# A change to a kernel

A Trainium2 kernel in Tile for eight cores. Each change is traced through the code before it is run; then its result is given, and at the end why.

## The inputs

From the reference program:

~~~python
D_MODEL = 2048
BATCH = 1
SEQ = 512
DEPTH = 1
MIX_WIDTH = D_MODEL
ATTN_WIDTH = MIX_WIDTH // 2
LRU_WIDTH = MIX_WIDTH - ATTN_WIDTH
HEAD_DIM = 128
N_ATTN_HEADS = ATTN_WIDTH // HEAD_DIM
N_LRU_BLOCKS = 8
LRU_BLOCK = LRU_WIDTH // N_LRU_BLOCKS
CONV_WIDTH = 4
LRU_C = 8.0
Q_BLOCK = 128
D_FF = -(-8 * D_MODEL // (3 * 256)) * 256
IN_WIDTH = 3 * ATTN_WIDTH + 2 * LRU_WIDTH
RMS_EPS = 1e-6
kernel_name = "hymba_stickbreak_rglru_swiglu_sandwich"
_drawn_inputs = setup_float32
def setup_float32(seed: int = 0) -> dict:
    key = jax.random.key(0)
    ks = jax.random.split(key, 20)
    f32 = jnp.float32
    def normal(k, shape, fan_in):
        return jax.random.normal(k, shape, f32) * (fan_in ** -0.5)
    def gain(k, shape):
        return 1.0 + 0.02 * jax.random.normal(k, shape, f32)
    def small(k, shape):
        return 0.01 * jax.random.normal(k, shape, f32)
    x = jax.random.normal(ks[0], (BATCH, SEQ, D_MODEL), f32)
    u = jax.random.uniform(ks[10], (DEPTH, LRU_WIDTH), f32, 0.9, 0.999)
    a0 = u ** (1.0 / LRU_C)
    lru_lambda = jnp.log(a0) - jnp.log1p(-a0)
    return {
        "x": x,
        "pre_mix_norm": gain(ks[1], (DEPTH, D_MODEL)),
        "post_mix_norm": gain(ks[2], (DEPTH, D_MODEL)),
        "pre_ffn_norm": gain(ks[3], (DEPTH, D_MODEL)),
        "post_ffn_norm": gain(ks[4], (DEPTH, D_MODEL)),
        "w_in": normal(ks[5], (DEPTH, D_MODEL, IN_WIDTH), D_MODEL),
        "conv_w": normal(ks[6], (DEPTH, CONV_WIDTH, LRU_WIDTH), CONV_WIDTH),
        "conv_b": small(ks[7], (DEPTH, LRU_WIDTH)),
        "w_rgate": normal(ks[8], (DEPTH, N_LRU_BLOCKS, LRU_BLOCK, LRU_BLOCK), LRU_BLOCK),
        "b_rgate": small(ks[9], (DEPTH, LRU_WIDTH)),
        "w_igate": normal(ks[11], (DEPTH, N_LRU_BLOCKS, LRU_BLOCK, LRU_BLOCK), LRU_BLOCK),
        "b_igate": small(ks[12], (DEPTH, LRU_WIDTH)),
        "lru_lambda": lru_lambda,
        "attn_out_norm": gain(ks[13], (DEPTH, ATTN_WIDTH)),
        "lru_out_norm": gain(ks[14], (DEPTH, LRU_WIDTH)),
        "w_out": normal(ks[15], (DEPTH, MIX_WIDTH, D_MODEL), MIX_WIDTH),
        "w_ffn_gate": normal(ks[16], (DEPTH, D_MODEL, D_FF), D_MODEL),
        "w_ffn_up": normal(ks[17], (DEPTH, D_MODEL, D_FF), D_MODEL),
        "w_ffn_down": normal(ks[18], (DEPTH, D_FF, D_MODEL), D_FF),
    }
def setup_float32(seed=0):
    import zlib
    import numpy as np
    out = dict(_drawn_inputs(seed))
    spreads = {}
    factors = {'post_mix_norm': 3.351,
     'pre_ffn_norm': 3.552,
     'post_ffn_norm': 17.421,
     'b_rgate': 26.828,
     'b_igate': 8.0,
     'attn_out_norm': 15.42,
     'lru_out_norm': 16.86}
    for name, (base, spread) in spreads.items():
        noise = np.random.default_rng([zlib.crc32(name.encode()), seed]).standard_normal(out[name].shape)
        drawn = base * np.exp(spread * noise) if base else spread * noise
        out[name] = __import__('jax').numpy.asarray(drawn.astype(out[name].dtype))
    for name, factor in factors.items():
        out[name] = (out[name] * factor).astype(out[name].dtype)
    return out
def setup_inputs():
    return {k: jnp.asarray(v).astype(jnp.bfloat16) for k, v in setup_float32(0).items()}
~~~

## The kernel

This version passes the check below. Parts that the changes do not touch are left out, as marked.

~~~python
import concourse.bass as bass
from concourse import mybir
from contextlib import ExitStack
BF = mybir.dt.bfloat16
F32 = mybir.dt.float32
I32 = mybir.dt.int32
ACT = mybir.ActivationFunctionType
ALU = mybir.AluOpType
AX = mybir.AxisListType.X
ALL = ("core_a", "core_b", "hbm")
GROUPS = [list(range(8))]
EPS = 1e-6
GELU_K = 0.7978845608028654
def input_shard_spec():
    return {
        "w_out": (None, None, ALL),
        "w_ffn_gate": (None, None, ALL),
        "w_ffn_up": (None, None, ALL),
        "w_ffn_down": (None, None, ALL),
        "conv_w": (None, None, ALL),
        "conv_b": (None, ALL),
        "w_rgate": (None, ALL, None, None),
# ... lines 23 to 31 left out
def kernel(tc, ins, outs):
# ... lines 33 to 36 left out
    V = nc.vector
    S = nc.scalar
    PE = nc.tensor
    SP = nc.sync
    def hold(later, earlier, why):
        tc.add_manual_dep(later.ins, earlier.ins.name,
                          mybir.DependencyInfo(mybir.DependencyClass.Sync, mybir.DependencyReason.DATA), reason=why)
    with ExitStack() as top:
        top.enter_context(tc.manual_schedule())
        P = top.enter_context(tc.sbuf_pool(name="perm", bufs=1))
        w_gu = P.tile([128, 16, 1408], BF, name="w_gu")
        XT = [P.tile([128, 8, 516], BF, name=f"XT{h}") for h in range(2)]
        x1m = P.tile([128, 4, 256], BF, name="x1m")
        xcol = P.tile([128, 4, 256], BF, name="xcol")
        Y = [P.tile([128, 8, 520], BF, name=f"Y{h}") for h in range(2)]
        M = [P.tile([128, 8, 524], BF, name=f"M{h}") for h in range(2)]
        mgd = P.tile([128, 4, 256], BF, name="mgd")
        g1bc = P.tile([128, 256], BF, name="g1bc")
        g3bc = P.tile([128, 256], BF, name="g3bc")
        gpre = P.tile([128, 16], F32, name="gpre")
        vec = P.tile([128, 10], F32, name="vec")
        gffn = P.tile([128, 18], F32, name="gffn")
        ident = P.tile([128, 128], BF, name="ident")
        identf = P.tile([128, 128], F32, name="identf")
        onesf = P.tile([128, 128], F32, name="onesf")
        ones1 = P.tile([128, 1], BF, name="ones1")
        onesb = P.tile([128, 128], BF, name="onesb")
        sxx = P.tile([128, 4], F32, name="sxx")
        halfc = P.tile([128, 8], F32, name="halfc")
        epsc = P.tile([128, 1], F32, name="epsc")
        tiny = P.tile([128, 1], F32, name="tiny")
        R1 = P.tile([128, 256], BF, name="R1")
        R2 = [P.tile([128, 256], F32, name=f"R2_{h}") for h in range(2)]
        r1 = [P.tile([128, 2], F32, name=f"r1_{h}") for h in range(2)]
        hmsg = P.tile([128, 5, 256], BF, name="hmsg0")
        hmix = [P.tile([64, 256], BF, name=f"hmix{h}") for h in range(2)]
        PS = top.enter_context(tc.psum_pool(name="ps", bufs=1))
        def acc(name, shape=(128, 256), dt=F32):
            return PS.tile(list(shape), dt, name=name, tag="acc", bufs=5)
        def tpb(name, shape, dt=BF):
            return PS.tile(list(shape), dt, name=name, tag="tp", bufs=3)
        ph1 = ExitStack()
        A = ph1.enter_context(tc.sbuf_pool(name="phaseA", bufs=1))
        w_out_sb = [A.tile([128, 8, 256], BF, name=f"w_out{i}") for i in range(2)]
        wing = {n: A.tile([128, 16, 128], BF, name=f"w_{n}") for n in "xgqkv"}
        gidx = {"q": 0, "k": 1, "v": 2, "x": 3, "g": 4}
        xg = [A.tile([128, 16, 256], BF, name=f"xg{h}") for h in range(2)]
        msgX = [A.tile([128, 516], BF, name=f"msgX{h}") for h in range(2)]
        Rbc = A.tile([128, 512], F32, name="Rbc")
        negones = A.tile([128, 128], BF, name="negones")
        Ltri = A.tile([128, 128], BF, name="Ltri")
        zeros = A.tile([128, 128], BF, name="zeros")
        maskT = A.tile([128, 128], BF, name="maskT")
        rcol = A.tile([128, 4], F32, name="rcol")
        hb = A.tile([128, 2], F32, name="hb")
        la = A.tile([128, 4], F32, name="la")
        c4 = A.tile([128, 2], F32, name="c4")
        dcw = A.tile([128, 4, 128], BF, name="dcw")
        wr = A.tile([128, 128], BF, name="wr")
        wi = A.tile([128, 128], BF, name="wi")
        rowA = A.tile([16, 128], BF, name="rowA")
        rowB = A.tile([10, 128], BF, name="rowB")
        rowC = A.tile([18, 128], BF, name="rowC")
        qT = A.tile([128, 512], BF, name="qT")
        kT = A.tile([128, 512], BF, name="kT")
        vt = A.tile([128, 4, 128], BF, name="vt")
        xl = A.tile([128, 3 + 512], BF, name="xl")
        ph0 = ExitStack()
        cc = ph0.enter_context(tc.collective(replica_groups=GROUPS, shared_outs=[t[:] for t in (*XT, *Y, *M)], sems=6))
        sX, sY, sM = cc.sems[0:2], cc.sems[2:4], cc.sems[4:6]
# ... lines 107 to 109 left out
        S.dma_start(out=rowA[:], in_=ins["pre_mix_norm"][0, :].rearrange("(k p) -> k p", p=128))
        S.dma_start(out=rowB[7:8, :], in_=ins["lru_lambda"][0:1, :])
        S.dma_start(out=rowB[0:4, :], in_=ins["conv_w"][0, :, :])
# ... lines 113 to 134 left out
        T = ph1.enter_context(tc.sbuf_pool(name="temps", bufs=1))
        def load_w(n, after=None):
# ... lines 137 to 140 left out
        def load_wo(i, after=None):
            d = SP.dma_start(out=w_out_sb[i][:], in_=ins["w_out"][0, i * 1024:(i + 1) * 1024, :].rearrange("(k p) f -> p k f", p=128))
            if after is not None:
                hold(d, after, "load behind an exchange")
        pieces = [("w_ffn_gate", 0, 320, 0), ("w_ffn_up", 256, 448, 320), ("w_ffn_up", 0, 256, 512),
                  ("w_ffn_gate", 320, 704, 768), ("w_ffn_up", 448, 704, 1152)]
        def load_gu(p, k0, k1, after=None):
            n, a, b, o = pieces[p]
            d = SP.dma_start(out=w_gu[:, k0:k1, o:o + b - a],
                             in_=ins[n][0, k0 * 128:k1 * 128, a:b].rearrange("(k p) f -> p k f", p=128))
            if after is not None:
                hold(d, after, "load behind an exchange")
# ... lines 153 to 159 left out
        def hs(h):
            return slice(h * 256, (h + 1) * 256)
        def rsqrt_pool(dst, src, n):
            g.tensor_tensor(out=dst, in0=src, in1=halfc[:, 0:n], op=ALU.pow)
        def rows_to_cols(row, n, dst):
            ps = tpb("rows", (128, n))
            PE.transpose(ps[:], row[0:n, :], ident[0:n, 0:n])
            V.tensor_copy(dst[:, 0:n], ps[:])
# ... lines 168 to 182 left out
        def warm(n):
            wp = tpb("warm", (128, 512), F32)
            for _ in range(n):
                PE.matmul(wp[:], onesb[:], onesb[:].unsqueeze(1).to_broadcast([128, 4, 128]), start=True, stop=True)
        xtp = {}
        def x_transpose(h):
            xtp[h] = tpb("xtp", (128, 2, 256))
            for t in range(2):
                for j in range(2):
                    PE.transpose(xtp[h][:, j, t * 128:(t + 1) * 128], xcol[:, 2 * h + t, j * 128:(j + 1) * 128], ident[:])
        def x_send(h):
            d = V.tensor_copy(msgX[h][:, 0:512], xtp[h][:].rearrange("p j f -> p (j f)"))
            cc.remote_dma_broadcast_einops(XT[h][:].bitcast(I32), msgX[h][:].bitcast(I32), remote_sem=sX[h], repeat="R p f -> S p R f")
            return d
        def x_t(h, kt):
            return XT[h][:, kt // 2, (kt % 2) * 256:(kt % 2) * 256 + 256]
        def x_gain(h, k0, k1, every=3):
            for kt in range(k0, k1):
                if kt % every == every - 1:
                    S.activation(out=xg[h][:, kt, :], in_=x_t(h, kt), func=ACT.Copy, scale=gpre[:, kt:kt + 1])
                else:
                    V.tensor_scalar(out=xg[h][:, kt, :], in0=x_t(h, kt), scalar1=gpre[:, kt:kt + 1], scalar2=None, op0=ALU.mult)
        def x_ffn_gain(h, kts, act=False):
            for kt in kts:
                if act:
                    S.activation(out=x_t(h, kt), in_=x_t(h, kt), func=ACT.Copy, scale=gffn[:, kt:kt + 1])
                else:
                    V.tensor_scalar(out=x_t(h, kt), in0=x_t(h, kt), scalar1=gffn[:, kt:kt + 1], scalar2=None, op0=ALU.mult)
        dgx = {}
        def row_scale(h, part):
            c = slice(2 * h, 2 * h + 2)
            if part == 0:
                V.tensor_reduce(out=sxx[:, c], in_=XT[h][:, :, 512:516].bitcast(F32).rearrange("p r f -> p f r"), axis=AX, op=ALU.add)
                S.activation(out=rcol[:, c], in_=sxx[:, c], func=ACT.Ln, scale=1.0 / 2048, bias=epsc[:])
                S.activation(out=rcol[:, c], in_=rcol[:, c], func=ACT.Exp, scale=-0.5)
            elif part == 1:
                dgx[h] = T.tile([128, 2, 128], F32, name="dgx")
                for t in range(2):
                    V.tensor_scalar(out=dgx[h][:, t, :], in0=identf[:], scalar1=rcol[:, 2 * h + t:2 * h + t + 1], scalar2=None, op0=ALU.mult)
            else:
                psr = tpb("psr", (128, 256), F32)
                PE.matmul(psr[:], onesf[:], dgx[h][:].rearrange("p t f -> p (t f)"), start=True, stop=True)
                V.tensor_copy(Rbc[:, hs(h)], psr[:])
        def project(n, h, ps=None, k0=0, k1=16):
            if ps is None:
                ps = acc(f"p{n}{h}")
            for kt in range(k0, k1):
                PE.matmul(ps[:], wing[n][:, kt, :], xg[h][:, kt, :], start=kt == 0, stop=kt == 15)
            return ps
        def evac_x(h, ps):
            V.tensor_tensor(out=xl[:, 3 + h * 256:3 + (h + 1) * 256], in0=ps[:], in1=Rbc[:, hs(h)], op=ALU.mult)
        def evac_q(h, ps):
            V.scalar_tensor_tensor(out=qT[:, hs(h)], in0=ps[:], scalar=128.0 ** -0.5, in1=Rbc[:, hs(h)], op0=ALU.mult, op1=ALU.mult)
        def evac_k(h, ps):
            V.tensor_tensor(out=kT[:, hs(h)], in0=ps[:], in1=Rbc[:, hs(h)], op=ALU.mult)
        def project_v(h):
            ps = acc(f"pv{h}", (128, 2, 128))
            for t in range(2):
                for kt in range(16):
                    PE.matmul(ps[:, t, :], xg[h][:, kt, t * 128:(t + 1) * 128], wing["v"][:, kt, :], start=kt == 0, stop=kt == 15)
            return ps
        def evac_v(h, ps):
            for t in range(2):
                V.tensor_scalar(out=vt[:, 2 * h + t, :], in0=ps[:, t, :], scalar1=rcol[:, 2 * h + t:2 * h + t + 1], scalar2=None, op0=ALU.mult)
        def ltile(name, dt=F32, bufs=1):
            return T.tile([128, 256], dt, name=name, tag=name, bufs=bufs)
        def conv(h):
            ps = acc("conv")
            for k in range(4):
                PE.matmul(ps[:], dcw[:, k, :], xl[:, k + h * 256:k + h * 256 + 256], start=k == 0, stop=k == 3)
            xc = ltile("xc", BF)
            V.tensor_scalar(out=xc[:], in0=ps[:], scalar1=convb, scalar2=None, op0=ALU.add)
            return xc
        def gates_mm(xc):
            gr = acc("gr")
            PE.matmul(gr[:], wr[:], xc[:], start=True, stop=True)
            gi = acc("gi")
            PE.matmul(gi[:], wi[:], xc[:], start=True, stop=True)
            return gr, gi
        def gates_act(gr, gi, xc):
            tr, ti, av, th, a2 = ltile("tr"), ltile("ti"), ltile("av"), ltile("th"), ltile("a2")
            S.activation(out=tr[:], in_=gr[:], func=ACT.Tanh, scale=0.5, bias=hb[:, 0:1])
            S.activation(out=ti[:], in_=gi[:], func=ACT.Tanh, scale=0.5, bias=hb[:, 1:2])
            S.activation(out=a2[:], in_=tr[:], func=ACT.Exp, scale=c4[:, 1:2], bias=c4[:, 1:2])
            S.activation(out=th[:], in_=tr[:], func=ACT.Tanh, scale=c4[:, 0:1], bias=c4[:, 0:1])
            S.activation(out=av[:], in_=tr[:], func=ACT.Exp, scale=c4[:, 0:1], bias=c4[:, 0:1])
            return av, th, ti, a2
        def gates_v(th, ti, a2, xc):
            V.scalar_tensor_tensor(out=th[:], in0=a2[:], scalar=1.0, in1=th[:], op0=ALU.add, op1=ALU.mult)
            V.scalar_tensor_tensor(out=ti[:], in0=ti[:], scalar=1.0, in1=xc[:], op0=ALU.add, op1=ALU.mult)
        def gelu_in(h, ps):
            gl, g3 = ltile("gl"), ltile("g3")
            V.tensor_tensor(out=gl[:], in0=ps[:], in1=Rbc[:, hs(h)], op=ALU.mult)
            S.activation(out=g3[:], in_=gl[:], func=ACT.Square)
            return gl, g3
        def gelu_u(gl, g3):
            V.scalar_tensor_tensor(out=g3[:], in0=g3[:], scalar=1.0 / 0.044715, in1=gl[:], op0=ALU.add, op1=ALU.mult)
            V.tensor_scalar(out=g3[:], in0=g3[:], scalar1=-80.0 / (2 * 0.044715 * GELU_K), scalar2=None, op0=ALU.max)
        def gelu_act(gl, g3):
            S.activation(out=g3[:], in_=g3[:], func=ACT.Exp, scale=-2.0 * 0.044715 * GELU_K)
            S.activation(out=g3[:], in_=g3[:], func=ACT.Ln, bias=1.0)
            S.activation(out=g3[:], in_=g3[:], func=ACT.Exp, scale=-1.0)
            V.tensor_tensor(out=gl[:], in0=g3[:], in1=gl[:], op=ALU.mult)
        hst = {}
        def scan_act(th):
            S.activation(out=th[:], in_=th[:], func=ACT.Ln, scale=-1.0, bias=tiny[:])
            S.activation(out=th[:], in_=th[:], func=ACT.Exp, scale=0.5)
        def scan_v(h, av, th, ti):
            V.scalar_tensor_tensor(out=ti[:], in0=ti[:], scalar=0.5, in1=th[:], op0=ALU.mult, op1=ALU.mult)
            hst[h] = ltile("hst", bufs=2)
            V.tensor_tensor_scan(out=hst[h][:], data0=av[:], data1=ti[:], initial=0.0 if h == 0 else hst[0][:, 255:256],
                                 op0=ALU.mult, op1=ALU.add)
        def lru_out(h, gl):
            yl = ltile("yl", bufs=2)
            V.tensor_tensor(out=yl[:], in0=hst[h][:], in1=gl[:], op=ALU.mult)
            return yl
# ... lines 299 to 302 left out
        NCOL = [[384], [512, 384]]
        def scores(h, b):
            z = tpb(f"z{h}{b}", (128, 512), F32)
            for kb, q0, q1, c0 in lay[h][b]:
                diag = q0 == kb * 128
                PE.matmul(z[:, c0:c0 + q1 - q0], kT[:, kb * 128:(kb + 1) * 128], qT[:, q0:q1], start=True, stop=not diag)
                if diag:
                    PE.matmul(z[:, c0:c0 + 128], ident[:], maskT[:], start=False, stop=True)
            return z
        def softplus(h, b, z, pool):
            n = NCOL[h][b]
            az = pool.tile([128, n], F32, name=f"az{h}{b}")
            S.activation(out=az[:], in_=z[:, 0:n], func=ACT.Abs)
            S.activation(out=az[:], in_=az[:], func=ACT.Exp, scale=-1.0)
            S.activation(out=az[:], in_=az[:], func=ACT.Ln, bias=1.0)
            return az
        def logs(h, b, z, az, pool):
            n = NCOL[h][b]
            sp = pool.tile([128, n], BF, name=f"sp{h}{b}")
            lb = pool.tile([128, n], F32, name=f"lb{h}{b}")
            V.scalar_tensor_tensor(out=sp[:], in0=z[:, 0:n], scalar=0.0, in1=az[:], op0=ALU.max, op1=ALU.add)
            V.scalar_tensor_tensor(out=lb[:], in0=z[:, 0:n], scalar=0.0, in1=az[:], op0=ALU.min, op1=ALU.subtract)
            return sp, lb
        def suffix(h, b, sps):
            s = tpb(f"s{h}{b}", (128, 512), F32)
            flat = [(bb, e) for bb in range(len(lay[h])) for e in lay[h][bb]]
            for kb, q0, q1, c0 in lay[h][b]:
                later = [(bb, e) for bb, e in flat if e[0] > kb]
                PE.matmul(s[:, c0:c0 + q1 - q0], Ltri[:], sps[b][:, c0:c0 + q1 - q0], start=True, stop=not later)
                for j, (bb, (jb, p0, p1, d0)) in enumerate(later):
                    PE.matmul(s[:, c0 + p0 - q0:c0 + q1 - q0], negones[:], sps[bb][:, d0:d0 + p1 - p0],
                              start=False, stop=j == len(later) - 1)
            return s
        def weights(h, b, s, lb, pool):
            n = NCOL[h][b]
            W = pool.tile([128, n], BF, name=f"W{h}{b}")
            V.tensor_tensor(out=lb[:], in0=s[:, 0:n], in1=lb[:], op=ALU.add)
            S.activation(out=W[:], in_=lb[:], func=ACT.Exp)
            return W
        def attn_out(h, Ws):
            yps = acc(f"y{h}")
            flat = [(b, e) for b in range(len(lay[h])) for e in lay[h][b]]
            for i, (b, (kb, q0, q1, c0)) in enumerate(flat):
                PE.matmul(yps[:, q0 - h * 256:q1 - h * 256], vt[:, kb, :], Ws[b][:, c0:c0 + q1 - q0],
                          start=i == 0, stop=i == len(flat) - 1)
            return yps
        msgY = [T.tile([128, 520], BF, name=f"msgY{h}") for h in range(2)]
        msgM = [T.tile([128, 524], BF, name=f"msgM{h}") for h in range(2)]
        sqt = {}
        def lru_msg(h, yl):
            sqt[h] = T.tile([128, 2, 256], BF, name="sq", bufs=2)
            S.activation(out=sqt[h][:, 1, :], in_=yl[:], func=ACT.Square)
            V.tensor_scalar(out=msgY[h][:, 256:512], in0=yl[:], scalar1=glr, scalar2=None, op0=ALU.mult)
        def attn_msg(h, yps):
            S.activation(out=sqt[h][:, 0, :], in_=yps[:], func=ACT.Square)
            V.tensor_scalar(out=msgY[h][:, 0:256], in0=yps[:], scalar1=gat, scalar2=None, op0=ALU.mult)
        def attn_send(h):
            sps = tpb("sps", (128, 4), F32)
            for t in range(2):
                for br in (1, 0):
                    PE.matmul(sps[:, 2 * t + br:2 * t + br + 1], sqt[h][:, br, t * 128:(t + 1) * 128], ones1[:], start=True, stop=True)
            d = V.tensor_copy(msgY[h][:, 512:520].bitcast(F32), sps[:])
            cc.remote_dma_broadcast_einops(Y[h][:].bitcast(I32), msgY[h][:].bitcast(I32), remote_sem=sY[h], repeat="R p f -> S p R f")
            return d
        def branch_rstd(h):
            st = T.tile([128, 4], F32, name="st", bufs=2)
            r = V.tensor_reduce(out=st[:], in_=Y[h][:, :, 512:520].bitcast(F32).rearrange("p r f -> p f r"), axis=AX, op=ALU.add)
            V.tensor_scalar(out=st[:], in0=st[:], scalar1=1.0 / 1024, scalar2=EPS, op0=ALU.mult, op1=ALU.add)
            g.tensor_tensor(out=st[:], in0=st[:], in1=halfc[:, 0:4], op=ALU.pow)
            return st, r
        def mix_mm(h, t):
            mps = acc(f"m{h}{t}", (128, 512))
            for br in (1, 0):
                for r in range(8):
                    PE.matmul(mps[:, br * 256:(br + 1) * 256], Y[h][:, r, br * 256 + t * 128:br * 256 + (t + 1) * 128],
                              w_out_sb[br][:, r, :], start=r == 0, stop=r == 7)
            return mps
        def mix_stats(h, t, mps, st):
            mst = msgM[h][:, 512:524].bitcast(F32)
            ma = ltile("ma", bufs=2)
            S.activation(out=ma[:], in_=mps[:, 0:256], func=ACT.Copy, scale=st[:, 2 * t:2 * t + 1])
            m = ltile("m", bufs=2)
            V.scalar_tensor_tensor(out=m[:], in0=mps[:, 256:512], scalar=st[:, 2 * t + 1:2 * t + 2], in1=ma[:], op0=ALU.mult, op1=ALU.add)
            mg = mgd[:, 2 * h + t, :]
            V.tensor_tensor(out=mg, in0=m[:], in1=g1bc[:], op=ALU.mult)
            j1 = ltile("junk", BF, bufs=3)
            S.activation(out=j1[:], in_=m[:], func=ACT.Square, accum_out=mst[:, t:t + 1])
            j2 = ltile("junk", BF, bufs=3)
            S.activation(out=j2[:], in_=mg, func=ACT.Square, accum_out=mst[:, 4 + t:5 + t])
            j3 = ltile("junk", BF, bufs=3)
            V.scalar_tensor_tensor(out=j3[:], in0=mg, scalar=1.0, in1=xcol[:, 2 * h + t, :], op0=ALU.mult, op1=ALU.mult,
                                   accum_out=mst[:, 2 + t:3 + t])
        def mix_send(h):
            mtp = tpb("mtp", (128, 2, 256))
            for t in range(2):
                for j in range(2):
                    PE.transpose(mtp[:, j, t * 128:(t + 1) * 128], mgd[:, 2 * h + t, j * 128:(j + 1) * 128], ident[:])
            for j in range(2):
                d = V.tensor_scalar(out=msgM[h][:, j * 256:(j + 1) * 256], in0=mtp[:, j, :], scalar1=g2own[:, j:j + 1], scalar2=None, op0=ALU.mult)
            cc.remote_dma_broadcast_einops(M[h][:].bitcast(I32), msgM[h][:].bitcast(I32), remote_sem=sM[h], repeat="R p f -> S p R f")
            return d
        s3t = {}
        def ffn_scale1(h):
            s3 = P.tile([128, 6], F32, name="s3", tag="s3", bufs=2)
            s3t[h] = s3
            first = V.tensor_reduce(out=s3[:], in_=M[h][:, :, 512:524].bitcast(F32).rearrange("p r f -> p f r"), axis=AX, op=ALU.add)
            u = P.tile([128, 4], F32, name="u", tag="u", bufs=2)
            V.tensor_scalar(out=u[:, 0:2], in0=s3[:, 0:2], scalar1=1.0 / 2048, scalar2=EPS, op0=ALU.mult, op1=ALU.add)
            g.tensor_tensor(out=r1[h][:], in0=u[:, 0:2], in1=halfc[:, 0:2], op=ALU.pow)
            return first
        def ffn_scale1b(h):
            dg = P.tile([128, 2, 128], BF, name="dgb", tag="dgb", bufs=1)
            for t in range(2):
                V.tensor_scalar(out=dg[:, t, :], in0=ident[:], scalar1=r1[h][:, t:t + 1], scalar2=None, op0=ALU.mult)
            rps = tpb("rps", (128, 256), F32)
            PE.matmul(rps[:], onesb[:], dg[:].rearrange("p t f -> p (t f)"), start=True, stop=True)
            V.tensor_copy(R1[:], rps[:])
        def bcast_rows(col, dst):
            dg = P.tile([128, 2, 128], F32, name="dg", tag="dg", bufs=1)
            for t in range(2):
                V.tensor_scalar(out=dg[:, t, :], in0=identf[:], scalar1=col[:, t:t + 1], scalar2=None, op0=ALU.mult)
            rps = tpb("rps", (128, 256), F32)
            PE.matmul(rps[:], onesf[:], dg[:].rearrange("p t f -> p (t f)"), start=True, stop=True)
            V.tensor_copy(dst[:], rps[:])
        def combine(h, r, eng):
            mv = M[h][:, r, 0:512].rearrange("p (j f) -> p j f", j=2)
            xv = XT[h][:, r, 0:512].rearrange("p (j f) -> p j f", j=2)
            eng.tensor_tensor(out=mv, in0=mv, in1=R1[:].unsqueeze(1).to_broadcast([128, 2, 256]), op=ALU.mult)
            eng.tensor_tensor(out=mv, in0=mv, in1=xv, op=ALU.add)
        def x1_own(h):
            for t in range(2):
                V.scalar_tensor_tensor(out=x1m[:, 2 * h + t, :], in0=mgd[:, 2 * h + t, :], scalar=r1[h][:, t:t + 1],
                                       in1=xcol[:, 2 * h + t, :], op0=ALU.mult, op1=ALU.add)
        def ffn_scale2(h):
            s3 = s3t[h]
            u = P.tile([128, 4], F32, name="u", tag="u", bufs=2)
            u1 = u[:, 0:2]
            V.tensor_tensor(out=u1, in0=s3[:, 4:6], in1=r1[h][:], op=ALU.mult)
            V.scalar_tensor_tensor(out=u1, in0=s3[:, 2:4], scalar=2.0, in1=u1, op0=ALU.mult, op1=ALU.add)
            V.tensor_tensor(out=u1, in0=u1, in1=r1[h][:], op=ALU.mult)
            V.tensor_tensor(out=u1, in0=u1, in1=sxx[:, 2 * h:2 * h + 2], op=ALU.add)
            V.tensor_scalar(out=u1, in0=u1, scalar1=0.0, scalar2=1.0 / 2048, op0=ALU.max, op1=ALU.mult)
            V.tensor_scalar(out=u1, in0=u1, scalar1=EPS, scalar2=None, op0=ALU.add)
            g.tensor_tensor(out=u[:, 2:4], in0=u1, in1=halfc[:, 0:2], op=ALU.pow)
            return u
        def ffn_scale2b(h, u):
            bcast_rows(u[:, 2:4], R2[h])
        def gcol(i):
            return 128 * i if i < 2 else 768 + 128 * (i - 2)
        def ucol(i):
            return 512 + 128 * i if i < 2 else (320 + 64 if i == 2 else 1152 + 128 * (i - 3))
        MIX = 256
        def gu_group(h, cols, names, k0=0, k1=16, ps=None):
            if ps is None:
                ps = [acc(f"{n}{h}") for n in names]
            for kt in range(k0, k1):
                for p_, c in zip(ps, cols):
                    PE.matmul(p_[:], w_gu[:, kt, c:c + 128], M[h][:, kt // 2, (kt % 2) * 256:(kt % 2) * 256 + 256], start=kt == 0, stop=kt == 15)
            return ps
        def swiglu(h, gp, up, dst, lo=0, n=128):
            gs = P.tile([128, 256], F32, name="gs", tag="gs", bufs=2)
            us = P.tile([128, 256], BF, name="us", tag="us", bufs=2)
            V.tensor_tensor(out=gs[:n, :], in0=gp, in1=R2[h][0:n, :], op=ALU.mult)
            S.activation(out=gs[:n, :], in_=gs[:n, :], func=ACT.Silu)
            V.tensor_tensor(out=us[:n, :], in0=up, in1=R2[h][lo:lo + n, :], op=ALU.mult)
            return g.tensor_tensor(out=dst, in0=gs[:n, :], in1=us[:n, :], op=ALU.mult)
# ... lines 469 to 473 left out
        for n in "qkgv":
            load_w(n, after=sent_x0)
        rows_to_cols(rowA, 16, gpre)
        warm(3)
        rows_to_cols(rowB, 10, vec)
        small_vectors()
        warm(6)
        SP.dma_start(out=rowC[0:16, :], in_=ins["pre_ffn_norm"][0, :].rearrange("(k p) -> k p", p=128))
        SP.dma_start(out=rowC[16:18, :], in_=ins["pre_ffn_norm"][0, bass.ds(pid_s * 256, 256)].rearrange("(k p) -> k p", p=128))
        SP.dma_start(out=g1bc[:], in_=ins["post_mix_norm"][0:1, :].to_broadcast([128, 256]))
        SP.dma_start(out=g3bc[:], in_=ins["post_ffn_norm"][0:1, :].to_broadcast([128, 256]))
        cc.wait_inc(sX[0], 16, acquire=[XT[0][:]])
        row_scale(0, 0)
        x_gain(0, 0, 6)
        row_scale(0, 1)
        x_gain(0, 6, 16)
        S.preload_act_table_set("exp_and_others")
        px = project("x", 0, None, 0, 12)
        row_scale(0, 2)
        project("x", 0, px, 12, 16)
        evac_x(0, px)
        sent_x1 = x_send(1)
        load_wo(1, after=sent_x1)
        pq = project("q", 0, None, 0, 8)
        xc = conv(0)
        project("q", 0, pq, 8, 12)
        gr, gi = gates_mm(xc)
        project("q", 0, pq, 12, 16)
        av, th, ti, a2 = gates_act(gr, gi, xc)
        evac_q(0, pq)
        gates_v(th, ti, a2, xc)
        S.preload_act_table_set("natural_log_exp_and_others")
        pk = project("k", 0)
        evac_k(0, pk)
        z = scores(0, 0)
        pg = project("g", 0)
        az = softplus(0, 0, z, T)
        gl0, g30 = gelu_in(0, pg)
        scan_act(th)
        sp0, lb0 = logs(0, 0, z, az, T)
        s = suffix(0, 0, [sp0])
        gelu_u(gl0, g30)
        pv = project_v(0)
        rows_to_cols(rowC, 18, gffn)
        W0 = weights(0, 0, s, lb0, T)
        gelu_act(gl0, g30)
        scan_v(0, av, th, ti)
        evac_v(0, pv)
        yl0 = lru_out(0, gl0)
        lru_msg(0, yl0)
        yps = attn_out(0, [W0])
        attn_msg(0, yps)
        cc.wait_inc(sX[1], 16, acquire=[XT[1][:]])
        sent_y0 = attn_send(0)
        load_wo(0, after=sent_y0)
        load_gu(0, 0, 8)
        load_gu(1, 0, 8)
        load_gu(2, 0, 8)
        row_scale(1, 0)
        x_gain(1, 0, 6, 2)
        row_scale(1, 1)
        x_gain(1, 6, 16, 2)
        S.preload_act_table_set("exp_and_others")
        x_ffn_gain(0, range(1, 16, 2), act=True)
        px = project("x", 1, None, 0, 12)
        cc.wait_inc(sY[0], 16, acquire=[Y[0][:]])
        st0, first_y = branch_rstd(0)
        row_scale(1, 2)
        project("x", 1, px, 12, 16)
        evac_x(1, px)
        x_ffn_gain(0, range(0, 8, 2))
        mp0 = mix_mm(0, 0)
        mix_stats(0, 0, mp0, st0)
        mp1 = mix_mm(0, 1)
        pq = project("q", 1, None, 0, 8)
        mix_stats(0, 1, mp1, st0)
        xc = conv(1)
        project("q", 1, pq, 8, 12)
        mix_send(0)
        gr, gi = gates_mm(xc)
        project("q", 1, pq, 12, 16)
        av, th, ti, a2 = gates_act(gr, gi, xc)
        S.preload_act_table_set("natural_log_exp_and_others")
        evac_q(1, pq)
        pk = project("k", 1)
        x_ffn_gain(0, range(8, 16, 2))
        evac_k(1, pk)
        gates_v(th, ti, a2, xc)
        pv = project_v(1)
        zb = scores(1, 1)
        za = scores(1, 0)
        evac_v(1, pv)
        pg = project("g", 1)
        azb = softplus(1, 1, zb, T)
        aza = softplus(1, 0, za, T)
        scan_act(th)
        cc.wait_inc(sM[0], 16, acquire=[M[0][:]])
        first_m = ffn_scale1(0)
        ffn_scale1b(0)
        for p in range(3):
            load_gu(p, 8, 16, after=first_m)
        for p in (3, 4):
            for k0 in (0, 8):
                load_gu(p, k0, k0 + 8)
        for r in range(6):
            combine(0, r, V)
            if r in (0, 2):
                combine(0, 6 + r // 2, g)
            if r == 1:
                gl1, g31 = gelu_in(1, pg)
        mixp, gp, up = gu_group(0, (MIX, gcol(0), ucol(0)), ("mix", "g", "u"))
        spb, lbb = logs(1, 1, zb, azb, T)
        spa, lba = logs(1, 0, za, aza, T)
        sb = suffix(1, 1, [spa, spb])
        sa = suffix(1, 0, [spa, spb])
        u = ffn_scale2(0)
        ffn_scale2b(0, u)
        Wb = weights(1, 1, sb, lbb, T)
        Wa = weights(1, 0, sa, lba, T)
        gelu_u(gl1, g31)
        gelu_act(gl1, g31)
        S.preload_act_table_set("silu_and_others")
        swiglu(0, mixp[0:64, :], mixp[64:128, :], hmix[0][:], lo=64, n=64)
        swiglu(0, gp[:], up[:], hmsg[:, 0, :])
        gp, up = gu_group(0, (gcol(1), ucol(1)), ("g", "u"), 0, 8)
        yps = attn_out(1, [Wa, Wb])
        scan_v(1, av, th, ti)
        yl1 = lru_out(1, gl1)
        lru_msg(1, yl1)
        attn_msg(1, yps)
        gu_group(0, (gcol(1), ucol(1)), ("g", "u"), 8, 16, (gp, up))
        attn_send(1)
        swiglu(0, gp[:], up[:], hmsg[:, 1, :])
        gp, up = gu_group(0, (gcol(2), ucol(2)), ("g", "u"))
        swiglu(0, gp[:], up[:], hmsg[:, 2, :])
        cc.wait_inc(sY[1], 16, acquire=[Y[1][:]])
        st1, _ = branch_rstd(1)
        mp0 = mix_mm(1, 0)
        mix_stats(1, 0, mp0, st1)
        mp1 = mix_mm(1, 1)
        mix_stats(1, 1, mp1, st1)
        x_ffn_gain(1, range(1, 16, 2), act=True)
        gp, up = gu_group(0, (gcol(3), ucol(3)), ("g", "u"), 0, 8)
        sent_m1 = mix_send(1)
        x_ffn_gain(1, range(0, 16, 2))
        x1_own(0)
        gu_group(0, (gcol(3), ucol(3)), ("g", "u"), 8, 16, (gp, up))
        swiglu(0, gp[:], up[:], hmsg[:, 3, :])
        gp, up = gu_group(0, (gcol(4), ucol(4)), ("g", "u"))
        swiglu(0, gp[:], up[:], hmsg[:, 4, :])
        cc.wait_inc(sM[1], 16, acquire=[M[1][:]])
        ph0.close()
        ph1.close()
        B = top.enter_context(tc.sbuf_pool(name="ffn", bufs=1, reuse_waits="tile"))
        H = [B.tile([128, 5, 8, 256], BF, name=f"H{h}") for h in range(2)]
        Hm = [B.tile([64, 8, 256], BF, name=f"Hm{h}") for h in range(2)]
        X1 = [B.tile([128, 8, 2, 256], BF, name=f"X1_{h}") for h in range(2)]
        w_d = B.tile([128, 8, 5, 256], BF, name="w_d")
        w_dm = B.tile([64, 8, 256], BF, name="w_dm")
        Ff = [Y[0][:].rearrange("p r f -> p (r f)"), Y[1][:].rearrange("p r f -> p (r f)")]
        F = [Ff[t // 2][:, (t % 2) * 2080:(t % 2) * 2080 + 2064].rearrange("p (r f) -> p r f", r=8) for t in range(4)]
        hmsgs = [hmsg, B.tile([128, 5, 256], BF, name="hmsg1")]
# ... lines 636 to 642 left out
        with tc.collective(replica_groups=GROUPS, shared_outs=[t[:] for t in (*H, *Hm, *X1, *Y)], sems=16) as c2:
            sems = list(c2.sems)
            def send_h(h, tiles):
                s_ = sems.pop()
                for q in tiles:
                    c2.remote_dma_broadcast_einops(H[h][:, q, :, :], hmsgs[h][:, q, :], remote_sem=s_, repeat="R p f -> S p R f")
                return s_, tiles
            def send_mix(h):
                s_ = sems.pop()
                c2.remote_dma_broadcast_einops(Hm[h][:], hmix[h][:], remote_sem=s_, repeat="R p f -> S p R f")
                return s_
            def send_x1(h):
                s_ = sems.pop()
                c2.remote_dma_broadcast_einops(X1[h][:].rearrange("p r t f -> p r (t f)"), x1m[:, 2 * h:2 * h + 2, :].rearrange("p t f -> p (t f)"),
                                               remote_sem=s_, repeat="R p f -> S p R f")
                return s_
            def arrive_h(h, sm, sent):
                c2.wait_inc(sm, 16, acquire=[Hm[h][:]])
                for s_, tiles in sent:
                    c2.wait_inc(s_, 16 * len(tiles), acquire=[H[h][:, tiles[0]:tiles[-1] + 1, :, :]])
            ffn_scale1(1)
            ffn_scale1b(1)
            for r in range(8):
                combine(1, r, V)
                if r == 4:
                    u = ffn_scale2(1)
            sm0 = send_mix(0)
            hs0 = [send_h(0, [0, 1, 2, 3, 4])]
            sx1 = [send_x1(0)]
            hs1 = []
            for i in range(5):
                if i == 0:
                    mixp, gp, up = gu_group(1, (MIX, gcol(0), ucol(0)), ("mix", "g", "u"))
                    ffn_scale2b(1, u)
                    swiglu(1, mixp[0:64, :], mixp[64:128, :], hmix[1][:], lo=64, n=64)
                    sm1 = send_mix(1)
                else:
                    gp, up = gu_group(1, (gcol(i), ucol(i)), ("g", "u"))
                swiglu(1, gp[:], up[:], hmsgs[1][:, i, :])
                hs1.append(send_h(1, [i]))
                if i == 0:
# ... lines 684 to 686 left out
            arrive_h(1, sm1, hs1)
            for h in range(2):
                c2.wait_inc(sx1[h], 16, acquire=[X1[h][:]])
            def down(t):
                h, tt = t // 2, t % 2
                tsl = slice(tt * 128, (tt + 1) * 128)
                dps = acc("dps")
                for r in range(8):
                    PE.matmul(dps[:], Hm[h][:, r, tsl], w_dm[:, r, :], start=r == 0, stop=False)
                for i in range(5):
                    for r in range(8):
                        PE.matmul(dps[:], H[h][:, i, r, tsl], w_d[:, r, i, :], start=False, stop=(i == 4 and r == 7))
                return dps
            def down_send(t, dps):
                fm = B.tile([128, 258], BF, name="fm", bufs=2)
                jf = B.tile([128, 256], BF, name="jf", bufs=2)
                S.activation(out=jf[:], in_=dps[:], func=ACT.Square, accum_out=fm[:, 256:258].bitcast(F32))
                V.tensor_tensor(out=fm[:, 0:256], in0=dps[:], in1=g3bc[:], op=ALU.mult)
                sF = sems.pop()
                c2.remote_dma_broadcast_einops(F[t].bitcast(I32), fm[:].bitcast(I32), remote_sem=sF, repeat="R p f -> S p R f")
                c2.wait_inc(sF, 16, acquire=[F[t]])
            def finish_rows(t):
                h, tt = t // 2, t % 2
                fs = B.tile([128, 2], F32, name="fs", bufs=2)
                V.tensor_reduce(out=fs[:, 0:1], in_=F[t][:, :, 256:258].bitcast(F32).rearrange("p r f -> p f r"), axis=AX, op=ALU.add)
                V.tensor_scalar(out=fs[:, 0:1], in0=fs[:, 0:1], scalar1=1.0 / 2048, scalar2=EPS, op0=ALU.mult, op1=ALU.add)
                rsqrt_pool(fs[:, 1:2], fs[:, 0:1], 1)
                ov = out[0, t * 128:(t + 1) * 128, :].rearrange("p (r f) -> p r f", r=8)
                for q in range(2):
                    rs = slice(4 * q, 4 * q + 4)
                    V.scalar_tensor_tensor(out=X1[h][:, rs, tt, :], in0=F[t][:, rs, 0:256], scalar=fs[:, 1:2], in1=X1[h][:, rs, tt, :], op0=ALU.mult, op1=ALU.add)
                    SP.dma_start(out=ov[:, rs, :], in_=X1[h][:, rs, tt, :])
            for t in range(4):
                dps = down(t)
                if t > 0:
                    finish_rows(t - 1)
                down_send(t, dps)
            finish_rows(3)
~~~

## The check

Each version is built for the chip and then run in the instruction-level simulator with its race detector on. The run must end, and the outputs must be finite and agree with the reference within bounds. A version can fail by a data race, a semaphore race, a deadlock, NaN or inf, wrong values, a read of memory that it has not written, or a refusal by the build. The simulator fills memory that was never written with NaN and refuses most reads of bytes that still belong to an earlier tile. Tile gives a tile its slot at its first write; tiles of one tag take their slots in the order in which the code first writes them, while other ready work may be reordered; a deadlock over slots is found when the kernel is built. The race detector takes semaphore waits and drains, with what follows from them, as order. Queue order serves between TensorE's matmuls and transposes, except in the row-tile case below; on another engine it does not order a compute instruction's write after an earlier compute instruction's read, whatever the distance. It also counts as data races, when nothing orders them, two engines on one PSUM bank and 32-partition quadrant, reads included; two matmuls from different row tiles of one tiling mode into one bank and quadrant; and two Pool instructions in which different Q7 cores both read or both write the same 16 partitions, the cores being counted from each operand's start partition. A wait on an engine's compute instruction covers its earlier compute instructions. Most reads of SBUF or PSUM bytes last written under another tensor's name are refused, padding included.

## Change 1, to the kernel above

~~~diff
--- before.py
+++ after.py
@@ -196,10 +196,13 @@
             return d
         def x_t(h, kt):
             return XT[h][:, kt // 2, (kt % 2) * 256:(kt % 2) * 256 + 256]
-        def x_gain(h, k0, k1, every=3):
-            for kt in range(k0, k1):
-                if kt % every == every - 1:
+        def x_gain(h, kts, eng):
+            for kt in kts:
+                if eng == "act":
                     S.activation(out=xg[h][:, kt, :], in_=x_t(h, kt), func=ACT.Copy, scale=gpre[:, kt:kt + 1])
+                elif eng == "pool":
+                    g.tensor_tensor(out=xg[h][:, kt:kt + 2, :], in0=XT[h][:, kt // 2, 0:512].rearrange("p (j f) -> p j f", j=2),
+                                    in1=gpre[:, kt:kt + 2].unsqueeze(2).to_broadcast([128, 2, 256]), op=ALU.mult)
                 else:
                     V.tensor_scalar(out=xg[h][:, kt, :], in0=x_t(h, kt), scalar1=gpre[:, kt:kt + 1], scalar2=None, op0=ALU.mult)
         def x_ffn_gain(h, kts, act=False):
@@ -223,11 +226,12 @@
                 psr = tpb("psr", (128, 256), F32)
                 PE.matmul(psr[:], onesf[:], dgx[h][:].rearrange("p t f -> p (t f)"), start=True, stop=True)
                 V.tensor_copy(Rbc[:, hs(h)], psr[:])
-        def project(n, h, ps=None, k0=0, k1=16):
+        def project(n, h, ps=None, k0=0, k1=16, order=tuple(range(16))):
             if ps is None:
                 ps = acc(f"p{n}{h}")
-            for kt in range(k0, k1):
-                PE.matmul(ps[:], wing[n][:, kt, :], xg[h][:, kt, :], start=kt == 0, stop=kt == 15)
+            for i in range(k0, k1):
+                kt = order[i]
+                PE.matmul(ps[:], wing[n][:, kt, :], xg[h][:, kt, :], start=i == 0, stop=i == 15)
             return ps
         def evac_x(h, ps):
             V.tensor_tensor(out=xl[:, 3 + h * 256:3 + (h + 1) * 256], in0=ps[:], in1=Rbc[:, hs(h)], op=ALU.mult)
@@ -316,11 +320,13 @@
             S.activation(out=az[:], in_=az[:], func=ACT.Exp, scale=-1.0)
             S.activation(out=az[:], in_=az[:], func=ACT.Ln, bias=1.0)
             return az
-        def logs(h, b, z, az, pool):
+        def logs(h, b, z, az, pool, mid=None):
             n = NCOL[h][b]
             sp = pool.tile([128, n], BF, name=f"sp{h}{b}")
             lb = pool.tile([128, n], F32, name=f"lb{h}{b}")
             V.scalar_tensor_tensor(out=sp[:], in0=z[:, 0:n], scalar=0.0, in1=az[:], op0=ALU.max, op1=ALU.add)
+            if mid is not None:
+                mid()
             V.scalar_tensor_tensor(out=lb[:], in0=z[:, 0:n], scalar=0.0, in1=az[:], op0=ALU.min, op1=ALU.subtract)
             return sp, lb
         def suffix(h, b, sps):
@@ -340,7 +346,7 @@
             S.activation(out=W[:], in_=lb[:], func=ACT.Exp)
             return W
         def attn_out(h, Ws):
-            yps = acc(f"y{h}")
+            yps = acc(f"y{h}") if h == 0 else tpb(f"y{h}", (128, 256), F32)
             flat = [(b, e) for b in range(len(lay[h])) for e in lay[h][b]]
             for i, (b, (kb, q0, q1, c0)) in enumerate(flat):
                 PE.matmul(yps[:, q0 - h * 256:q1 - h * 256], vt[:, kb, :], Ws[b][:, c0:c0 + q1 - q0],
@@ -436,14 +442,15 @@
         def ffn_scale2(h):
             s3 = s3t[h]
             u = P.tile([128, 4], F32, name="u", tag="u", bufs=2)
-            u1 = u[:, 0:2]
-            V.tensor_tensor(out=u1, in0=s3[:, 4:6], in1=r1[h][:], op=ALU.mult)
-            V.scalar_tensor_tensor(out=u1, in0=s3[:, 2:4], scalar=2.0, in1=u1, op0=ALU.mult, op1=ALU.add)
-            V.tensor_tensor(out=u1, in0=u1, in1=r1[h][:], op=ALU.mult)
-            V.tensor_tensor(out=u1, in0=u1, in1=sxx[:, 2 * h:2 * h + 2], op=ALU.add)
-            V.tensor_scalar(out=u1, in0=u1, scalar1=0.0, scalar2=1.0 / 2048, op0=ALU.max, op1=ALU.mult)
-            V.tensor_scalar(out=u1, in0=u1, scalar1=EPS, scalar2=None, op0=ALU.add)
-            g.tensor_tensor(out=u[:, 2:4], in0=u1, in1=halfc[:, 0:2], op=ALU.pow)
+            u1, u2 = u[:, 0:2], u[:, 2:4]
+            g.tensor_tensor(out=u1, in0=s3[:, 4:6], in1=r1[h][:], op=ALU.mult)
+            g.tensor_tensor(out=u1, in0=u1, in1=s3[:, 2:4], op=ALU.add)
+            g.tensor_tensor(out=u1, in0=u1, in1=s3[:, 2:4], op=ALU.add)
+            g.tensor_tensor(out=u1, in0=u1, in1=r1[h][:], op=ALU.mult)
+            g.tensor_tensor(out=u1, in0=u1, in1=sxx[:, 2 * h:2 * h + 2], op=ALU.add)
+            g.tensor_scalar(out=u1, in0=u1, scalar1=0.0, scalar2=1.0 / 2048, op0=ALU.max, op1=ALU.mult)
+            g.tensor_scalar(out=u1, in0=u1, scalar1=EPS, scalar2=None, op0=ALU.add)
+            g.tensor_tensor(out=u2, in0=u1, in1=halfc[:, 0:2], op=ALU.pow)
             return u
         def ffn_scale2b(h, u):
             bcast_rows(u[:, 2:4], R2[h])
@@ -484,9 +491,10 @@
         SP.dma_start(out=g3bc[:], in_=ins["post_ffn_norm"][0:1, :].to_broadcast([128, 256]))
         cc.wait_inc(sX[0], 16, acquire=[XT[0][:]])
         row_scale(0, 0)
-        x_gain(0, 0, 6)
+        x_gain(0, (0, 1, 3, 4), "dve")
+        x_gain(0, (2, 5, 8, 11, 14), "act")
         row_scale(0, 1)
-        x_gain(0, 6, 16)
+        x_gain(0, (6, 7, 9, 10, 12, 13, 15), "dve")
         S.preload_act_table_set("exp_and_others")
         px = project("x", 0, None, 0, 12)
         row_scale(0, 2)
@@ -505,71 +513,74 @@
         S.preload_act_table_set("natural_log_exp_and_others")
         pk = project("k", 0)
         evac_k(0, pk)
+        gl_in = {}
         z = scores(0, 0)
         pg = project("g", 0)
         az = softplus(0, 0, z, T)
-        gl0, g30 = gelu_in(0, pg)
         scan_act(th)
-        sp0, lb0 = logs(0, 0, z, az, T)
+        sp0, lb0 = logs(0, 0, z, az, T, mid=lambda: gl_in.update(v=gelu_in(0, pg)))
+        gl0, g30 = gl_in["v"]
         s = suffix(0, 0, [sp0])
+        pv = project_v(0)
+        W0 = weights(0, 0, s, lb0, T)
         gelu_u(gl0, g30)
-        pv = project_v(0)
-        rows_to_cols(rowC, 18, gffn)
-        W0 = weights(0, 0, s, lb0, T)
         gelu_act(gl0, g30)
         scan_v(0, av, th, ti)
         evac_v(0, pv)
+        cc.wait_inc(sX[1], 16, acquire=[XT[1][:]])
+        x_gain(1, (8, 10, 12, 14), "pool")
+        x_gain(1, (0, 1, 2, 3), "act")
+        yps = attn_out(0, [W0])
         yl0 = lru_out(0, gl0)
         lru_msg(0, yl0)
-        yps = attn_out(0, [W0])
         attn_msg(0, yps)
-        cc.wait_inc(sX[1], 16, acquire=[XT[1][:]])
+        px = project("x", 1, None, 0, 4)
         sent_y0 = attn_send(0)
         load_wo(0, after=sent_y0)
         load_gu(0, 0, 8)
         load_gu(1, 0, 8)
         load_gu(2, 0, 8)
         row_scale(1, 0)
-        x_gain(1, 0, 6, 2)
+        x_gain(1, (4, 5, 6, 7), "dve")
         row_scale(1, 1)
-        x_gain(1, 6, 16, 2)
         S.preload_act_table_set("exp_and_others")
-        x_ffn_gain(0, range(1, 16, 2), act=True)
-        px = project("x", 1, None, 0, 12)
+        project("x", 1, px, 4, 12)
         cc.wait_inc(sY[0], 16, acquire=[Y[0][:]])
         st0, first_y = branch_rstd(0)
         row_scale(1, 2)
         project("x", 1, px, 12, 16)
         evac_x(1, px)
-        x_ffn_gain(0, range(0, 8, 2))
+        rows_to_cols(rowC, 18, gffn)
+        x_ffn_gain(0, range(0, 6))
         mp0 = mix_mm(0, 0)
         mix_stats(0, 0, mp0, st0)
         mp1 = mix_mm(0, 1)
-        pq = project("q", 1, None, 0, 8)
+        pq = project("q", 1)
         mix_stats(0, 1, mp1, st0)
+        mix_send(0)
         xc = conv(1)
-        project("q", 1, pq, 8, 12)
-        mix_send(0)
+        pk = project("k", 1, None, 0, 8)
+        evac_q(1, pq)
         gr, gi = gates_mm(xc)
-        project("q", 1, pq, 12, 16)
+        project("k", 1, pk, 8, 16)
         av, th, ti, a2 = gates_act(gr, gi, xc)
         S.preload_act_table_set("natural_log_exp_and_others")
-        evac_q(1, pq)
-        pk = project("k", 1)
-        x_ffn_gain(0, range(8, 16, 2))
+        x_ffn_gain(0, range(6, 13))
         evac_k(1, pk)
         gates_v(th, ti, a2, xc)
+        x_ffn_gain(0, range(13, 16), act=True)
         pv = project_v(1)
         zb = scores(1, 1)
         za = scores(1, 0)
         evac_v(1, pv)
-        pg = project("g", 1)
         azb = softplus(1, 1, zb, T)
         aza = softplus(1, 0, za, T)
         scan_act(th)
+        pg = project("g", 1, None, 0, 8)
         cc.wait_inc(sM[0], 16, acquire=[M[0][:]])
         first_m = ffn_scale1(0)
         ffn_scale1b(0)
+        project("g", 1, pg, 8, 16)
         for p in range(3):
             load_gu(p, 8, 16, after=first_m)
         for p in (3, 4):
@@ -581,26 +592,26 @@
                 combine(0, 6 + r // 2, g)
             if r == 1:
                 gl1, g31 = gelu_in(1, pg)
-        mixp, gp, up = gu_group(0, (MIX, gcol(0), ucol(0)), ("mix", "g", "u"))
+        mixp, gp0, up0 = gu_group(0, (MIX, gcol(0), ucol(0)), ("mix", "g", "u"))
         spb, lbb = logs(1, 1, zb, azb, T)
         spa, lba = logs(1, 0, za, aza, T)
         sb = suffix(1, 1, [spa, spb])
         sa = suffix(1, 0, [spa, spb])
         u = ffn_scale2(0)
-        ffn_scale2b(0, u)
         Wb = weights(1, 1, sb, lbb, T)
         Wa = weights(1, 0, sa, lba, T)
         gelu_u(gl1, g31)
         gelu_act(gl1, g31)
         S.preload_act_table_set("silu_and_others")
-        swiglu(0, mixp[0:64, :], mixp[64:128, :], hmix[0][:], lo=64, n=64)
-        swiglu(0, gp[:], up[:], hmsg[:, 0, :])
         gp, up = gu_group(0, (gcol(1), ucol(1)), ("g", "u"), 0, 8)
+        ffn_scale2b(0, u)
         yps = attn_out(1, [Wa, Wb])
         scan_v(1, av, th, ti)
         yl1 = lru_out(1, gl1)
         lru_msg(1, yl1)
         attn_msg(1, yps)
+        swiglu(0, mixp[0:64, :], mixp[64:128, :], hmix[0][:], lo=64, n=64)
+        swiglu(0, gp0[:], up0[:], hmsg[:, 0, :])
         gu_group(0, (gcol(1), ucol(1)), ("g", "u"), 8, 16, (gp, up))
         attn_send(1)
         swiglu(0, gp[:], up[:], hmsg[:, 1, :])
@@ -619,9 +630,16 @@
         x1_own(0)
         gu_group(0, (gcol(3), ucol(3)), ("g", "u"), 8, 16, (gp, up))
         swiglu(0, gp[:], up[:], hmsg[:, 3, :])
-        gp, up = gu_group(0, (gcol(4), ucol(4)), ("g", "u"))
-        swiglu(0, gp[:], up[:], hmsg[:, 4, :])
+        gp, up = gu_group(0, (gcol(4), ucol(4)), ("g", "u"), 0, 12)
         cc.wait_inc(sM[1], 16, acquire=[M[1][:]])
+        ffn_scale1(1)
+        ffn_scale1b(1)
+        gu_group(0, (gcol(4), ucol(4)), ("g", "u"), 12, 16, (gp, up))
+        for r in range(8):
+            combine(1, r, V)
+            if r == 1:
+                swiglu(0, gp[:], up[:], hmsg[:, 4, :])
+                u = ffn_scale2(1)
         ph0.close()
         ph1.close()
         B = top.enter_context(tc.sbuf_pool(name="ffn", bufs=1, reuse_waits="tile"))
@@ -660,12 +678,6 @@
                 c2.wait_inc(sm, 16, acquire=[Hm[h][:]])
                 for s_, tiles in sent:
                     c2.wait_inc(s_, 16 * len(tiles), acquire=[H[h][:, tiles[0]:tiles[-1] + 1, :, :]])
-            ffn_scale1(1)
-            ffn_scale1b(1)
-            for r in range(8):
-                combine(1, r, V)
-                if r == 4:
-                    u = ffn_scale2(1)
             sm0 = send_mix(0)
             hs0 = [send_h(0, [0, 1, 2, 3, 4])]
             sx1 = [send_x1(0)]
@@ -687,15 +699,15 @@
             arrive_h(1, sm1, hs1)
             for h in range(2):
                 c2.wait_inc(sx1[h], 16, acquire=[X1[h][:]])
-            def down(t):
+            def down(t, c0=0, c1=256):
                 h, tt = t // 2, t % 2
                 tsl = slice(tt * 128, (tt + 1) * 128)
-                dps = acc("dps")
+                dps = acc("dps", (128, c1 - c0))
                 for r in range(8):
-                    PE.matmul(dps[:], Hm[h][:, r, tsl], w_dm[:, r, :], start=r == 0, stop=False)
+                    PE.matmul(dps[:], Hm[h][:, r, tsl], w_dm[:, r, c0:c1], start=r == 0, stop=False)
                 for i in range(5):
                     for r in range(8):
-                        PE.matmul(dps[:], H[h][:, i, r, tsl], w_d[:, r, i, :], start=False, stop=(i == 4 and r == 7))
+                        PE.matmul(dps[:], H[h][:, i, r, tsl], w_d[:, r, i, c0:c1], start=False, stop=(i == 4 and r == 7))
                 return dps
             def down_send(t, dps):
                 fm = B.tile([128, 258], BF, name="fm", bufs=2)
@@ -709,13 +721,19 @@
                 h, tt = t // 2, t % 2
                 fs = B.tile([128, 2], F32, name="fs", bufs=2)
                 V.tensor_reduce(out=fs[:, 0:1], in_=F[t][:, :, 256:258].bitcast(F32).rearrange("p r f -> p f r"), axis=AX, op=ALU.add)
-                V.tensor_scalar(out=fs[:, 0:1], in0=fs[:, 0:1], scalar1=1.0 / 2048, scalar2=EPS, op0=ALU.mult, op1=ALU.add)
-                rsqrt_pool(fs[:, 1:2], fs[:, 0:1], 1)
+                S.activation(out=fs[:, 1:2], in_=fs[:, 0:1], func=ACT.Ln, scale=1.0 / 2048, bias=epsc[:])
+                S.activation(out=fs[:, 1:2], in_=fs[:, 1:2], func=ACT.Exp, scale=-0.5)
                 ov = out[0, t * 128:(t + 1) * 128, :].rearrange("p (r f) -> p r f", r=8)
+                fr = M[t % 2][:, :, 0:256]
                 for q in range(2):
                     rs = slice(4 * q, 4 * q + 4)
-                    V.scalar_tensor_tensor(out=X1[h][:, rs, tt, :], in0=F[t][:, rs, 0:256], scalar=fs[:, 1:2], in1=X1[h][:, rs, tt, :], op0=ALU.mult, op1=ALU.add)
+                    if q == 0:
+                        V.tensor_scalar(out=fr[:, rs, :], in0=F[t][:, rs, 0:256], scalar1=fs[:, 1:2], scalar2=None, op0=ALU.mult)
+                    else:
+                        S.activation(out=fr[:, rs, :], in_=F[t][:, rs, 0:256], func=ACT.Copy, scale=fs[:, 1:2])
+                    V.tensor_tensor(out=X1[h][:, rs, tt, :], in0=fr[:, rs, :], in1=X1[h][:, rs, tt, :], op=ALU.add)
                     SP.dma_start(out=ov[:, rs, :], in_=X1[h][:, rs, tt, :])
+            S.preload_act_table_set("natural_log_exp_and_others")
             for t in range(4):
                 dps = down(t)
                 if t > 0:
~~~

### Trace

1. The hunks in order.
   - `x_gain` takes a list and an engine, with a new Pool form (`XT`, `gpre`, `xg`). `project` gains `order`, and `logs` gains `mid`.
   - `attn_out(1)` moves from tag `acc` (5 banks) to `tp` (3 banks).
   - `ffn_scale2` moves to Pool (`u`, `s3`, `r1`, `sxx`).
   - The h=0 schedule: gains, `gelu_in` through `mid`, `rowC` transposed later, `sX[1]` wait earlier, first four k-tiles of `px` for h=1 ahead of `attn_send(0)`.
   - The h=1 schedule: `x_ffn_gain(0)` regrouped, `pq`/`pk`/`pg` regrouped, `gp0, up0` held longer.
   - `ffn_scale1(1)`, `combine(1)` and `ffn_scale2(1)` move out of `c2` to before `ph0.close()`.
   - `down` gains a column range. `finish_rows` uses Ln/Exp and stages through `M[t % 2]`, with half the scaling on ScalarE.

2. Coverage of `xg`. For h=0, dve has 0,1,3,4, then 6,7,9,10,12,13,15, and act has 2,5,8,11,14: all sixteen. For h=1, act has 0–3, dve 4–7, and pool 8,10,12,14, each writing kt and kt+1: all sixteen. On Pool at kt=8, `XT[h][:, 4, 0:512]` split with j=2 is tiles 8 and 9, matching `x_t`; `gpre[:, 8:10]` broadcast over 256 gives each its own gain. At kt=14 the row is 7 and the columns 14:16, in range. Operands are SBUF and start at partition 0, so each Q7 core keeps its own partitions. The fp32 and bf16 inputs mix, as `gs` and `us` do in `swiglu`.

3. Does any `project` call read `xg[1]` too soon? `project("x", 1, None, 0, 4)` reads tiles 0–3 from ScalarE, issued just above. The 4–12 call follows the Pool and dve gains. `order` keeps its default, so start falls at kt 0 and stop at 15. XT[1] is acquired by `cc.wait_inc(sX[1], 16, ...)` before the first gain. That wait needs only `x_send(1)` from each core, already issued, so moving it ahead of the new reads closes no cycle.

4. `gffn` now arrives later. `rows_to_cols(rowC, 18, gffn)` follows `evac_x(1, px)`, and the first printed `x_ffn_gain(0, range(0, 6))` comes after it. The early odd-tile call is removed. Ranges 0–6, 6–13 and 13–16 cover each tile once, before `combine(0, ...)` reads XT[0]. The definition of `g2own` is left out; its first printed use, in `mix_send(0)`, also follows the transpose. No early reader appears.

5. `mid`: V runs sp0, then the gelu product of `pg`, then lb0. `pg` is projected before `logs`, so V waits on nothing later. `gl_in["v"]` is filled during the call. `suffix` needs only sp0. `gelu_u` moves behind `weights`, with `g30` already squared.

6. Accumulator banks, h=1, by first write: px, mp0, mp1, pq, conv in five slots; then pk after px, gr after mp0, gi after mp1, pv after conv, then pg, mix, g0, u0, g1, u1, each in a slot that an earlier tile has freed. Is each release issued before the wait?
   - mp0 and mp1 are read by `mix_stats`, ahead of gr and gi.
   - pq is released by `evac_q`, which needs PE only up to the end of `conv(1)`, since V issues the `xc` write first. conv is released by the `xc` write.
   - pg is released by `gelu_in(1, pg)` at r==1, after PE finishes k 8–16.
   - g1 and u1 make five live with mix, g0 and u0; yps would be a sixth, but it now sits in `tp`. The later gp2 takes mix, which `swiglu(0, mixp...)` frees before it in V order.

   No slot waits on PE work queued behind its own allocation.

7. The `tp` slots: zb and za hold two and the R1 `rps` takes the third. V copies `rps` to R1 before combine, so sb gets that slot. sa takes the slot freed by `logs(1,1)`, and the R2 `rps` the one freed by `logs(1,0)`. y1 needs sb freed by `weights(1, 1, ...)`, which V issues before `ffn_scale2b`. PE order is g1/u1 k 0–8, R2 `rps`, y1; V order is weights, gelu, dg, R2 copy, scan, `attn_msg`. V waits only for work PE reaches. sps1 then reuses sa. No cycle is found. ScalarE and VectorE both read y1 in `attn_msg`, but as accesses to one tile the framework serializes them by bank, the hazard the Trainium skill states in "PSUM — Partial Sum Buffer".

8. Interleaved accumulation: `pg` is interrupted by `rps`, `pk` by `gr`/`gi`, and gp4/up4 at k=12 by the R1 `rps`. On that page a `first_mm` clears only its own 2 KiB bank in the quadrants written. Each tile is in its own bank, so partial sums survive.

9. `ffn_scale2` on Pool: s3[4:6]·r1, plus s3[2:4] twice, times r1, plus sxx. This equals the former 2·s3 form. `max` then `mult` with immediates, the eps add and pow follow; all operands are SBUF at partition 0 and [128, 2], and each in-place step is a tracked dependency. `u` has two slots: scale1(0), scale2(0), scale1(1), scale2(1). The third waits for the `r1[0]` pow, the fourth for `ffn_scale2b(0, u)`, both earlier. `ffn_scale2b(0, u)` still precedes any rebinding of `u`, and the R2[0] readers follow it.

10. The moved h=1 FFN preparation. `wait_inc(sM[1], 16, acquire=[M[1][:]])` precedes the reduce. V: reduce, dg, R1 copy, combine 0 and 1, then `swiglu` on gp4. PE: k 0–12, R1 `rps`, k 12–16. V waits for 12–16, and PE waits only for dg; this runs through. Both `x_ffn_gain(1)` calls precede combine(1), whose trips r=0..7 all run before `gu_group(1)`. `ffn_scale2b(1, u)` in the loop receives the `u` set at r==1. XT, M, R1, r1 and s3 belong to P, so closing ph0 and ph1 removes none of them.

11. `finish_rows` writes `M[t % 2][:, :, 0:256]`. Can a peer still write M? M[0] and M[1] were each awaited to 16 after one broadcast round, and `c2` shares H, Hm, X1 and Y, not M. The last local readers are `gu_group(0, gcol(4))` and `gu_group(1, ...)`, both earlier and tracked. Both halves of `fr` (r 0–4 on V, 4–8 on ScalarE) are written before the add, under the name M. At t=2 the ScalarE write follows V's t=0 read as a tracked dependency. The final trip t=3 uses M[1] likewise.

12. The values there: Ln with scale 1/2048 and `epsc`, then Exp at −0.5, is the same form as `row_scale`, which uses `epsc` already. The Trainium skill, "ScalarE: Activation LUTs", measures Exp at 165 ULP at most over [1,2), far under bf16 rounding. The staged product adds one bf16 rounding on data already sent as bf16 and stored as bf16, so an error of output-rounding size. The `natural_log_exp_and_others` preload precedes the loop, which then uses Square, Copy, Ln and Exp. `down` with 0:256 is unchanged, and `fr` needs no new space.

13. No failing access is found. The riskiest new access is staging in M, closed by the completed `sM` waits and M's absence from `c2`. Next is the five-live `acc` stretch, closed by placing y1 in `tp`. The residual risk is an operand rule on Pool for the broadcast product or `tensor_scalar`. The forecast is a pass.

Verdict before the run: it passes the check (chance of passing: 85 in 100).

### Result

The version passed the check.

## Why change 1 passed

A near version deadlocked:

~~~text
concourse.bass_interp.DeadlockException: Deadlock detected!
Tile y1_894 (needed by I-895, InstMatmult from kernel.py::352) is waiting for a slot of tag 'acc' of pool 'ps' (bufs=5); all of that tag's slots are held by g0_778, g0_870, mix0_777, u0_779, u0_871.
If the tiles on a line above must be live at the same time, raise bufs= for their tag or give some of them another tag.
Core 0, ins I-896, InstMatmult from kernel.py::352 deadlocked waiting for instruction I-895, InstMatmult from kernel.py::352 to start in instruction I-896
Core 0, ins I-897, InstMatmult from kernel.py::352 deadlocked waiting for instruction I-896, InstMatmult from kernel.py::352 to start in instruction I-897
[cut]
~~~

From that version to this one:

~~~diff
--- before.py
+++ after.py
@@ -347,5 +347,5 @@
             return W
         def attn_out(h, Ws):
-            yps = acc(f"y{h}")
+            yps = acc(f"y{h}") if h == 0 else tpb(f"y{h}", (128, 256), F32)
             flat = [(b, e) for b in range(len(lay[h])) for e in lay[h][b]]
             for i, (b, (kb, q0, q1, c0)) in enumerate(flat):
~~~

The rule comes from the code and the message: tag `acc` has `bufs=5`, and a tile gets a slot only when one is free at its first write.

The change delays `swiglu(0, mixp[0:64, :], ...)` and `swiglu(0, gp0[:], up0[:], ...)` until after `attn_msg(1, yps)`. When `attn_out(1, [Wa, Wb])` starts, `mixp`, `gp0` and `up0` are unread, and `gp, up` of `gcol(1)` are half accumulated. That is five live tiles.

The near version still put `y1` in `acc`. Its message lists those five holders: mix0_777, g0_778, u0_779, g0_870 and u0_871. The first three are freed only by the swiglus that VectorE issues after it reads `y1` in `attn_msg`. The last two need the k 8–16 matmuls, which TensorE issues after `y1`. So y1_894 waits on readers and matmuls queued behind it.

The passing line `tpb(f"y{h}", (128, 256), F32)` takes a `tp` slot instead. Of its three, sb's is free once `weights(1, 1, sb, lbb, T)` has read it, work that VectorE issues earlier. For h == 0 `acc` stays. Before the change, both swiglus stood ahead of `attn_out(1, ...)` and freed three banks. A deadlock over slots is found when the kernel is built, so the near version failed before any output was compared.

On a chip. No chip run of this version is shown, and a pass in the simulator leaves that open.

The trace in hindsight. The forecast was right. Step 6 decided it: it counted mix, g0, u0, g1 and u1 live and called yps "a sixth, but it now sits in `tp`", which the near version's message confirms name by name. Step 7 closed the other half by giving y1 the slot that sb leaves. Step 13 ranked the staging in M above the `acc` stretch, though the near run broke at the latter. The result settles the doubt it left over Pool operands for the build and simulator only. Step 4 rested partly on the left-out definition of `g2own`.

To carry over. When readers of accumulators are moved behind a later matmul group, count the tag's tiles live at that group's first write against `bufs`, and check that each slot's release is issued before the work that waits for it.
